# A change to a kernel

A Trainium2 kernel in raw Bass. Each change is traced through the code before it is run; then its result is given, and at the end why.

## The inputs

From the reference program:

~~~python
D_MODEL = 1024
BATCH = 1
SEQ = 256
DEPTH = 2
GRID_W = 64
CTX_LEN = 256
EPS = 1e-6
N_MOD = 6
HEAD_DIM = 64
N_Q_HEADS = 8
N_KV_HEADS = 2
Q_PER_KV = N_Q_HEADS // N_KV_HEADS
WINDOW = 128
ATTN_BLOCK = 128
BAND = 3 * ATTN_BLOCK
ROPE_BASE = 10000.0
FNET_GROUPS = 4
FNET_GROUP_DIM = 128
FNET_WIDTH = FNET_GROUPS * FNET_GROUP_DIM
HYENA_WIDTH = 512
HYENA_ORDER = 2
SHORT_CONV = 3
FILTER_EMB = 33
FILTER_BANDS = (FILTER_EMB - 1) // 2
FILTER_HIDDEN = 64
DECAY_TARGET = 1e-2
FAST_DECAY_PCT = 0.3
SLOW_DECAY_PCT = 1.5
ATTN_WIDTH = N_Q_HEADS * HEAD_DIM
KV_WIDTH = N_KV_HEADS * HEAD_DIM
N_BRANCHES = 3
Q_OFF = 0
K_OFF = Q_OFF + ATTN_WIDTH
V_OFF = K_OFF + KV_WIDTH
F_OFF = V_OFF + KV_WIDTH
H_OFF = F_OFF + FNET_WIDTH
G_OFF = H_OFF + (HYENA_ORDER + 1) * HYENA_WIDTH
IN_WIDTH = G_OFF + N_BRANCHES * D_MODEL
N_EXPERTS = 16
N_GROUPS = 4
EXPERTS_PER_GROUP = N_EXPERTS // N_GROUPS
TOP_K = 2
EXPERT_FF = 1024
EXPERT_BLOCK = 128
~~~

The reference program's inputs, by name, type and shape:

~~~text
x: float32 [1, 256, 1024]
c: float32 [1, 1024]
ctx: float32 [1, 256, 1024]
c_ctx: float32 [1024]
w_mod: float32 [2, 1024, 6144]
b_mod: float32 [2, 6144]
norm_mix: float32 [2, 1024]
norm_ffn: float32 [2, 1024]
w_in: float32 [2, 1024, 5888]
attn_sink: float32 [2, 8]
conv_w: float32 [2, 3, 1536]
conv_b: float32 [2, 1536]
filt_w1: float32 [2, 33, 64]
filt_b1: float32 [2, 64]
filt_freq: float32 [2, 64]
filt_w2: float32 [2, 64, 64]
filt_b2: float32 [2, 64]
filt_w3: float32 [2, 64, 2048]
hyena_bias: float32 [2, 2, 512]
w_branch_attn: float32 [2, 512, 1024]
w_branch_fnet: float32 [2, 512, 1024]
w_branch_hyena: float32 [2, 512, 1024]
w_out: float32 [2, 1024, 1024]
w_router: float32 [1024, 16]
b_router: float32 [16]
w_exp_gate: float32 [2, 16, 1024, 1024]
w_exp_up: float32 [2, 16, 1024, 1024]
w_exp_down: float32 [2, 16, 1024, 1024]
norm_final: float32 [1024]
~~~

## The kernel

This version passes the check below. Parts that the changes do not touch are left out, as marked.

~~~python
from contextlib import ExitStack
import concourse.bass as bass
from concourse import mybir
F32 = mybir.dt.float32
F32R = mybir.dt.float32r
I32 = mybir.dt.int32
ALU = mybir.AluOpType
ACT = mybir.ActivationFunctionType
AX = mybir.AxisListType
P = 128
D = 1024
KB = D // P
SEQ = 256
DEPTH = 2
# ... lines 15 to 20 left out
CH = 512
# ... lines 22 to 41 left out
C_EXP = C_MASK + 2 * 512
C_END = C_EXP + 64
# ... lines 44 to 49 stand in the diff
    return NH // NKV * g + (j ^ g)
def plan_jobs(l):
    T = tokens_of(l)
    S = list(range(len(T) // 2))
# ... lines 54 to 65 stand in the diff
        job("dve", "in", l, "kv", tb)
    for tb in T:
        job("act", "in", l, "f", tb)
    for tb in range(4):
        job("act", "kT", l, tb)
    for tb in T:
        job("act", "qT", l, tb)
    for s in S:
        for g in range(5):
            if g < 4:
                job("act", "fp", l, s, g)
# ... lines 77 to 95 left out
    for tb in T:
# ... lines 97 to 104 left out
    for tb in T:
        for half in range(2):
# ... lines 107 to 133 left out
def hybrid_kernel(nc, A, out):
# ... lines 135 to 144 left out
    DONE = {n: i + 1 for i, n in enumerate(order)}
    TAKEN, seen = {}, {"act": 0, "dve": 0}
    for n in order:
        seen[taker[n]] += 1
        TAKEN[n] = seen[taker[n]]
# ... lines 150 to 169 left out
        for key, _, _ in mix[n_mix:until]:
# ... lines 171 to 180 left out
    with ctx:
        def sb(name, shape, dt=F32):
            return ctx.enter_context(nc.sbuf_tensor(name, shape, dt))
        def sem(name):
            return ctx.enter_context(nc.semaphore(name))
# ... lines 186 to 191 left out
        hT = sb("hT", [P, KB, 512])
        work_at = -(-nc.sbuf_base // 32) * 32
        work = sb("work", [P, 8192])
        mixed_at = -(-nc.sbuf_base // 32) * 32
        mixed = sb("mixed", [P, 7168])
# ... lines 197 to 213 left out
        made_spectra = [spectra, mixed[:, 0:5120].rearrange("p (o b n) -> p o b n", o=2, b=5)]
# ... lines 215 to 221 left out
        w3 = [mixed[:, at:at + 1024].rearrange("p (o n) -> p o n", o=2) for at in (0, 6144)]
        decay = [t.rearrange("p (i n) -> p i n", i=2) for t in (mixed[:, 1024:2048], work[:, 6144:7168])]
# ... lines 224 to 230 stand in the diff
        B_bc = work[:, 2048:4096].rearrange("p (s n) -> p s n", s=2)
        G_bc = work[:, 4096:6144].rearrange("p (s n) -> p s n", s=2)
        hrow = work[:, 6144:8192].rearrange("p (i n) -> p i n", i=2)
        h2row = [hrow[:, 0, :], hrow[:, 1, :], mixed[:, 4096:5120], mixed[:, 5120:6144]]
        four = work[:, 0:1280]
        P_buf = work[:, 0:3120].rearrange("p (i g n) -> p i g n", i=3, g=2)
        PT = work[:, 3120:5168].rearrange("p (i g k n) -> p i g k n", i=2, g=2, k=4)
        inv_sum = work[:, 5632:6144].rearrange("p (i g n) -> p i g n", i=2, g=2)
        stage = work[:, 0:3072].rearrange("p (i j n) -> p i j n", i=2, j=3)
        Yspec = work[:, 0:4096].rearrange("p (s b n) -> p s b n", s=2, b=4)
        hy_tmp = work[:, 4096:5120].rearrange("p (i n) -> p i n", i=2)
        rope_tmp = work[:, 4096:5120].rearrange("p (i n) -> p i n", i=2)
        krow = work[:, 5120:5632].rearrange("p (t n) -> p t n", t=4)
        conv_w = [mixed[:, at:at + 2048].rearrange("p (j n) -> p j n", j=4) for at in (5120, 3072)]
        qrow = work[:, 6144:8192].rearrange("p (t n) -> p t n", t=4)
        got_a = lent(0, 4096).rearrange("p (i n) -> p i n", i=4)
        got_b = lent(4096, 4096).rearrange("p (i n) -> p i n", i=4)
# ... lines 248 to 257 left out
        hexp = mixed[:, 5120:6144].rearrange("p (i n) -> p i n", i=2)
# ... lines 259 to 299 left out
        w_tok = sb("w_tok", [P, 2, 4])
# ... lines 301 to 308 left out
        x_dram = nc.dram_tensor("x_dram", (P * 2, D), F32, kind="Internal").ap()
# ... lines 310 to 327 left out
        mm_done = sem("mm_done")
        act_took = sem("act_took")
        dve_took = sem("dve_took")
# ... lines 331 to 335 left out
        ab_loaded = sem("ab_loaded")
        g_loaded = sem("g_loaded")
        squared = sem("squared")
        scaled = sem("scaled")
        var_ready = sem("var_ready")
        root_ready = sem("root_ready")
        rows_ready = sem("rows_ready")
        filt_loaded = [sem(f"filt_loaded{i}") for i in range(DEPTH)]
        taps_loaded = [sem(f"taps_loaded{i}") for i in range(DEPTH)]
        four_loaded = sem("four_loaded")
        bias_loaded = sem("bias_loaded")
        sin_in = sem("sin_in")
# ... lines 348 to 354 stand in the diff
        hT_high = sem("hT_high")
        mT_high = sem("mT_high")
# ... lines 357 to 393 left out
        got_loaded = [sem(f"got_loaded{i}") for i in range(4)]
        got_ready = sem("got_ready")
        combined = sem("combined")
# ... lines 397 to 399 left out
        over = [{n: sem(f"over{l}_{n}") for n in ("w", "idx", "xs", "xt", "xe", "gu", "s", "h", "ht", "he", "d", "ys",
                                                  "st", "got", "pace")} for l in range(DEPTH)]
        ctx.enter_context(nc.allow_non_contiguous_dma(reason="small vectors laid along the partitions"))
# ... lines 403 to 409 stand in the diff
            at = 2048 if g else 4608
            return mixed[:, at:at + CH], mixed[:, at + CH:at + 2 * CH]
# ... lines 412 to 463 left out
        def _(sp):
            owner = [None] * N_RAW
            def wait_place(i):
                if owner[i] is not None:
                    sp.wait_ge(owner[i][0], owner[i][1])
            def conv_weights(l, c):
                if c == 2:
                    sp.wait_ge(conv_done, 3 * T_BEFORE[l] + len(tokens_of(l)))
                w, loaded = conv_w[c % 2], convw_loaded[c % 2]
                sp.dma_start(w[:, 0:3, :], A["conv_w"][l, :, c * HY:(c + 1) * HY].partition_broadcast(P)).then_inc(loaded, 16)
                sp.dma_start(w[:, 3, :], A["conv_b"][l, c * HY:(c + 1) * HY].partition_broadcast(P)).then_inc(loaded, 16)
            def conv_rows(l, c, s):
                i = 3 * T_BEFORE[l] + c * len(tokens_of(l)) + 2 * s
                for b in range(2):
                    sp.wait_ge(hp_stored[b], 16 * (i // 2 + 1))
                for tt in range(2):
                    if i >= 2:
                        sp.wait_ge(conv_done, i - 1)
                    for j in range(3):
                        r = tt * P + j
                        sp.dma_start(stage[:, i % 2, j, :], hp_dram[2 * l + s, r:r + P, c * HY:(c + 1) * HY])\
                            .then_inc(stage_loaded[i % 2], 16)
                    i += 1
            for dst, src in filter_weights(0):
                sp.dma_start(dst, src).then_inc(filt_loaded[0], 16)
            for u in range(KB):
                dst, loaded, _ = unit_at(u)
                sp.dma_start(dst, unit_src(u)).then_inc(loaded, 16)
                if u == 1:
                    for to, w in tap_weights(0):
                        sp.dma_start(to, w).then_inc(taps_loaded[0], 16)
                if u == 3:
                    sp.dma_start(const[:, :], A["k_const"]).then_inc(const_loaded, 16)
            owner[3] = (unit_used, 1)
            n = 0
            for l in range(DEPTH):
                until = layer_start[l + 1] if l + 1 < DEPTH else len(mix)
                while n < until:
                    key, src, last = mix[n]
# ... lines 503 to 508 left out
                    for half in range(2):
                        wait_place(2 * s + half)
                        part = slice(half * k2, (half + 1) * k2)
                        sp.dma_start(dst[:, part, :], src[:, part, :]).then_inc(slot_loaded[2 * s + half], 16)
# ... lines 513 to 516 left out
                    if key[0] == "in":
                        seqs = range(len(tokens_of(l)) // 2)
                        if key[2] == "x1":
                            sp.wait_ge(mm_done, DONE[("hT", l, 0, 0, 0)])
                            if l == 0:
                                sp.wait_ge(mod_stored, 64)
                                sp.wait_ge(zero_stored, 64)
                            conv_weights(l, 0)
                            for o in range(2):
                                sp.wait_ge(spec_stored[o], 16 * (l + 1))
# ... lines 527 to 535 left out
                def load(e, p):
                    i = position(e, p) % N_RAW
                    if isinstance(e, int) and e == 0 and p < N_RAW:
                        wait_place(i)
                        if i // 2 == 2:
                            sp.wait_ge(mm_done, DONE[("o", l, 1, tokens_of(l)[-1])])
                    else:
                        sp.wait_ge(lo_done, ready_at(e, p) + (l * PER_LAYER - N_RAW))
# ... lines 544 to 559 left out
                with sp.If(busiest > P):
# ... lines 561 to 573 left out
                    sp.wait_ge(o["d"], NE * OVER_BLOCKS[l])
            sp.wait_ge(final_ready, 1)
            sp.dma_start(out[0, 0:P, :], final_rows[:, 0, :]).then_inc(out_stored, 16)
            sp.wait_ge(final_ready, 2)
            sp.dma_start(out[0, P:2 * P, :], final_rows[:, 1, :]).then_inc(out_stored, 16)
            sp.wait_ge(out_stored, 32)
        @block.gpsimd
        def _(pool):
            def rows_of(l, j):
                return mod_dram[l, :, j, :].partition_broadcast(P)
# ... lines 584 to 627 left out
            pool.dma_start(B_bc, rows_of(0, 0)).then_inc(ab_loaded, 16)
            pool.dma_start(A_bc, rows_of(0, 1)).then_inc(ab_loaded, 16)
            def store_spectra(l):
                for o in range(2):
                    pool.wait_ge(dve_took, TAKEN[("fk", l, o, 4)])
                    pool.dma_start(spec_dram[l, :, o * 5 * HY:(o + 1) * 5 * HY],
                                   made_spectra[l][:, o, :, :].rearrange("p b n -> p (b n)")).then_inc(spec_stored[o], 16)
            store_spectra(0)
# ... lines 636 to 644 stand in the diff
                    pool.wait_ge(spec_stored[o], 16 * (l + 1))
                pool.dma_start(spectra.rearrange("p o b n -> p (o b n)"), spec_dram[l]).then_inc(spec_loaded, 16)
                u0, u1 = UNITS_BEFORE[l + 1], UNITS_BEFORE[l + 2]
                pool.wait_ge(mm_done, DONE[("qT", l, T[-1])])
                load_unit(l, u0)
                pool.wait_ge(mm_done, DONE[("fy", l, len(T) // 2 - 1, 3)])
                pool.dma_start(hy_bias, A["hyena_bias"][l].partition_broadcast(P)).then_inc(bias_loaded, 16)
                pool.wait_ge(mm_done, DONE[("pv", l, T[-1], NH // NKV - 1)])
                bias_rows(u0 // KB)
                pool.wait_ge(y_ready, 2 * (T_BEFORE[l] + len(T)))
                pool.wait_ge(mm_done, DONE[("c", l, 1, len(T) // 2 - 1, 1)])
                if l:
                    pool.dma_start(G_bc, rows_of(l, 2)).then_inc(g_loaded, 16)
                for u in range(u0 + 1, u1):
# ... lines 659 to 661 left out
                    if u > u0 + KB and u % KB == 3:
                        pool.wait_ge(mod_stored, 64 * (u // KB))
                        bias_rows(u // KB)
                        if l == 0 and u // KB == 2:
                            pool.dma_start(G_bc, rows_of(l, 2)).then_inc(g_loaded, 16)
                pool.wait_ge(mm_done, DONE[("g", l, 2, 1, T[-1])])
# ... lines 668 to 674 left out
                pool.dma_start(B_bc, rows_of(l, 3)).then_inc(ab_loaded, 16)
                pool.dma_start(A_bc, rows_of(l, 4)).then_inc(ab_loaded, 16)
                for k, tb in enumerate(T):
                    if k == len(T) - 1:
                        pool.wait_ge(dve_took, TAKEN[("o", l, 1, T[-1])])
                        pool.dma_start(G_bc, rows_of(l, 5)).then_inc(g_loaded, 16)
                    pool.wait_ge(rows_ready, ROWS_AT[l, 1] + k + 1)
                    pool.dma_start(h2_of[l][tb * P:(tb + 1) * P, :], h2row[k]).then_inc(h2_stored[k % 2], 16)
# ... lines 683 to 687 left out
                pool.wait_ge(scattered, 16 * 2 * (T_BEFORE[l] + len(T)))
# ... lines 689 to 693 left out
                for b in range(2):
                    pool.wait_ge(h2_stored[b], 16 * (T_BEFORE[l] + len(T)) // 2)
                if l + 1 < DEPTH:
                    pool.wait_ge(dve_took, TAKEN[("tot", l)])
# ... lines 698 to 716 left out
                pool.wait_ge(dve_took, TAKEN[("tot", l)])
# ... lines 718 to 737 left out
                for k, tb in enumerate(T):
                    for i2, got in ((0, got_a), (1, got_b)):
                        pool.indirect_dma_start(got[:, k, :], None, ys_dram[:, :],
                                                bass.IndirectOffsetOnAxis(ap=idx_tok[:, i2, tb:tb + 1], axis=0),
                                                bounds_check=P * NE - 1, oob_is_err=False).then_inc(got_loaded[k], 16)
                with pool.If(busiest > P):
                    for k, tb in enumerate(T):
                        pool.wait_ge(got_loaded[k], 32 * (l + 1))
                        for i2, got in ((0, got_a), (1, got_b)):
                            pool.indirect_dma_start(got[:, k, :], None, ys_over[l][:, :],
                                                    bass.IndirectOffsetOnAxis(ap=idx_beyond[:, i2, tb:tb + 1], axis=0),
                                                    bounds_check=P * m_over - 1, oob_is_err=False).then_inc(o["got"], 16)
                    pool.wait_ge(o["got"], 32 * len(T))
# ... lines 751 to 761 stand in the diff
        def _(act):
            took = [0]
            def take(name):
                assert taker[name] == "act" and TAKEN[name] == took[0] + 1, name
                took[0] += 1
                act.wait_ge(mm_done, DONE[name])
                return bank[(DONE[name] - 1) % N_BANK]
            act.dma_start(c_raw[:, 0, :], A["c"].rearrange("o (p k) -> p (o k)", p=P)).then_inc(c_loaded, 16)
            act.dma_start(c_raw[:, 1, :], A["c_ctx"].rearrange("(p k) -> p k", p=P)).then_inc(c_loaded, 16)
            for i, name in enumerate(("filt_b1", "filt_freq", "filt_b2")):
                for rows in (slice(0, 64), slice(64, P)):
                    act.dma_start(fcol[rows, :, i], A[name].rearrange("l h -> h l")).then_inc(fcol_loaded, 16)
            act.wait_ge(c_loaded, 32)
            nc.scalar.activation(c_act[:, :, :], c_raw[:, :, :].rearrange("p s k -> p k s"), ACT.Silu).then_inc(c_ready, 1)
# ... lines 776 to 788 stand in the diff
                nc.scalar.activation(stat[:, 2, at:at + nt], stat[:, 1, at:at + nt], ACT.Sqrt).then_inc(root_ready, 1)
            def split_high(key):
                c = SPLIT_NO[key]
                s, v = slot_at[key]
                for q in range(4):
# ... lines 794 to 796 left out
                    elif key[0] == "o" and key[2] == 1:
                        T = tokens_of(key[1])
                        act.wait_ge(dve_took, TAKEN[("b", key[1], 2, 1, T[min(q, len(T) - 1)])])
                    else:
                        if q < 3:
                            act.wait_ge(split_used, 3 * (c - 1) + q + 1)
                        else:
                            act.wait_ge(mm_done, DONE[SPLIT[c - 1][1]])
                    cols, n = quarter(key, q)
                    nc.scalar.activation(high_of(key, q)[:, 0:n], ring[:, cols], ACT.Copy).then_inc(split_hi, 1)
                    yield
            def high_parts(l, tb, half, name, out_sem):
                act.wait_ge(mm_done, DONE[name])
# ... lines 810 to 821 left out
            def filter_step(l, g):
# ... lines 823 to 826 left out
                if g in (2, 4):
                    o = g // 4
                    for tt in range(2):
                        act.wait_ge(dve_took, TAKEN[("f3", l, o, 1, tt)])
                        if o:
                            act.wait_ge(mm_done, DONE[("fn", l, 0)])
                        nc.scalar.activation(filt_abs[l][:, tt, :], filt_pm[l][:, 1, tt, :], ACT.Abs).then_inc(diff_abs, 1)
            for kind, *what in OPENING:
                if kind == "filter":
# ... lines 836 to 854 stand in the diff
                for c, name in enumerate(("v", "x1", "x2")):
                    ahead = split_high(("in", l, ("x1", "x2", "q")[c]))
                    begin, end = (len(T) - 1, len(T)) if c == 0 else (0, len(T) // 2)
                    for k, tb in enumerate(T):
                        if k == begin:
                            for _ in range(3):
                                next(ahead)
                        if k == end:
                            next(ahead)
# ... lines 864 to 869 left out
                        act.dma_start(hp_dram[2 * l + tb // 2, r:r + P, c * HY:(c + 1) * HY], hstage[:, i % 2, :])\
                            .then_inc(hp_stored[i % 2], 16)
# ... lines 872 to 877 stand in the diff
                ahead = split_high(("g", l, 0, 0))
                for _ in range(3):
                    next(ahead)
                act.wait_ge(conv_done, 3 * T_BEFORE[l] + 2 * len(T))
                for k, tb in enumerate(T):
                    if k == len(T) // 2:
                        next(ahead)
# ... lines 885 to 923 left out
                for br in range(3):
                    for n in range(2):
# ... lines 926 to 928 left out
                        if br and n == 0:
                            act.wait_ge(dve_took, TAKEN[("b", l, br - 1, 1, T[-1])])
# ... lines 931 to 934 left out
                        if n == 0:
                            w = len(T) * P
                            if br:
                                act.wait_ge(mm_done, DONE[("b", l, br - 1, 1, T[-1])])
                            else:
                                act.wait_ge(act_took, TAKEN[("yhT", l, T[-1])])
                                act.wait_ge(dve_took, TAKEN[("pv", l, T[-1], NH // NKV - 1)])
# ... lines 942 to 948 left out
                for tb in T:
                    for half in range(2):
                        high_parts(l, tb, half, ("mT", l, tb, half), mT_high)
                    for _ in range(4 // len(T)):
# ... lines 953 to 959 stand in the diff
                    if k >= 2:
                        logits(l, T[k - 2])
# ... lines 962 to 964 left out
                act.wait_ge(act_took, TAKEN[("r", l, T[-1])])
# ... lines 966 to 968 left out
                def high(e, p):
# ... lines 970 to 976 left out
                    if isinstance(e, int) and ready_at(e, p) <= N_SPLIT:
                        act.wait_ge(dve_took, TAKEN[("o", l, 1, T[-1])])
# ... lines 979 to 1061 left out
        def _(dve):
            steps = [0]
            took = [0]
            def link(ins):
                steps[0] += 1
                ins.then_inc(dve_step, 1)
                dve.wait_ge(dve_step, steps[0])
# ... lines 1069 to 1073 left out
            def TT(o, a, b, op):
                return nc.vector.tensor_tensor(o, a, b, op)
# ... lines 1076 to 1088 left out
            def hidden_layer(l, n):
# ... lines 1090 to 1094 left out
                nc.vector.tensor_scalar(h0, b[rows, 0:SEQ], fcol[rows, l, 2 * n:2 * n + 1], fcol[rows, l, 1:2],
                                        ALU.add, ALU.mult).then_inc(dve_took, 1)
# ... lines 1097 to 1107 left out
            def taps(l, o):
                if o:
                    dve.wait_ge(mm_done, DONE[("fk", l, 0, 4)])
                else:
                    dve.wait_ge(taps_loaded[l], 48)
                for sign in (1, 0):
                    for tt in range(2):
                        b = take(("f3", l, o, sign, tt))
                        TT(filt_pm[l][:, sign, tt, :], b[:, :], decay[l][:, tt, :], ALU.mult).then_inc(dve_took, 1)
                        dve.wait_ge(dve_took, took[0])
                for tt in range(2):
                    dve.wait_ge(diff_abs, 4 * l + 2 * o + tt + 1)
# ... lines 1120 to 1122 left out
                    TT(most_of, filt_pm[l][:, 0, tt, :], most_of, ALU.max).then_inc(abs_ready, 1)
            def tap_norm(l, o):
                b = take(("fn", l, o))
                nc.vector.reciprocal(rnorm[l], b[:, :]).then_inc(dve_took, 1)
                dve.wait_ge(dve_took, took[0])
            def tap_spectra(l, o):
                for k in range(5):
                    b = take(("fk", l, o, k))
                    TT(made_spectra[l][:, o, k, :], b[:, :], rnorm[l], ALU.mult).then_inc(dve_took, 1)
# ... lines 1132 to 1144 left out
            def inverse_rms(ph, at, nt, n=0):
                cols = slice(at, at + nt)
                s0, s1, s2, s3, s4 = (stat[:, i, cols] for i in range(5))
                dve.wait_ge(squared, SQUARES[ph] + at + nt)
                nc.vector.tensor_scalar(s1, s0, 1.0 / D, EPS, ALU.mult, ALU.add).then_inc(var_ready, 1)
                dve.wait_ge(root_ready, ROOTS[ph] + n + 1)
                link(nc.vector.reciprocal(s3, s2))
                link(TT(s4, s3, s3, ALU.mult))
                link(TT(s4, s4, s1, ALU.mult))
                link(nc.vector.tensor_scalar(s4, s4, -0.5, 1.5, ALU.mult, ALU.add))
                link(TT(s3, s3, s4, ALU.mult))
            def split_low(key):
                for q in range(4):
                    dve.wait_ge(split_hi, 4 * SPLIT_NO[key] + q + 1)
                    cols, n = quarter(key, q)
                    TT(m_lo[:, cols], ring[:, cols], high_of(key, q)[:, 0:n].bitcast(F32), ALU.subtract).then_inc(split_lo, 1)
                    yield
            link(nc.vector.memset(side[0:64, :], 1.0))
# ... lines 1163 to 1168 stand in the diff
            dve.wait_ge(small_loaded, N_SMALL)
            def low_parts(l, tb, half, name, lo, in_sem, v):
                b = take(name)
                dve.wait_ge(in_sem, v)
                TT(lo[:, tb, 4 * half:4 * half + 4, :], b[:, :].rearrange("p (k n) -> p k n", k=4),
# ... lines 1174 to 1201 stand in the diff
                sin = rope[:, tb, 2 * j + 1, :].rearrange("p (a b i) -> p a b i", a=2, b=2)
                t0 = rope_tmp[:, 0, 0:w].rearrange("p (h d) -> p h d", h=nh)
# ... lines 1204 to 1217 left out
            for l in range(DEPTH):
                T = tokens_of(l)
                nt = len(T)
                def convolve(c):
                    i = 3 * T_BEFORE[l] + c * nt
                    dve.wait_ge(convw_loaded[c % 2], 32 * ((2 * l + c // 2 if c % 2 == 0 else l) + 1))
                    for tb in T:
# ... lines 1225 to 1228 left out
                        link(TT(zt, st[:, 0, :], st[:, 1, :], ALU.add))
                        link(TT(zt, zt, st[:, 2, :], ALU.add))
                        TT(zt, zt, conv_w[c % 2][:, 3, :], ALU.add).then_inc(conv_done, 1)
                        i += 1
# ... lines 1233 to 1251 stand in the diff
                        dve.wait_ge(mm_done, DONE[("hT", l, 0, 3, 1)])
                    if tb < 2:
# ... lines 1254 to 1260 left out
                for c, name in ((1, "q"), (2, "kv")):
                    conv = convolve(c)
                    low = split_low(("in", l, name))
# ... lines 1264 to 1269 left out
                low = split_low(("in", l, "f"))
# ... lines 1271 to 1289 left out
                dve.wait_ge(mm_done, DONE[("fy", l, nt // 2 - 1, 3)])
                link(nc.vector.tensor_scalar(minus_sink, sink[:, l, :], -1.0, None, ALU.mult))
                def heads_of(a, j):
                    step = head_of(1, j) - head_of(0, j)
                    return a[:, j:j + step + 1:step]
                def row_sums(i):
                    dve.wait_ge(exp_done, 2 * (pb + i + 1))
                    link(nc.vector.reciprocal(inv_row[:, i % 4, :], row_sum[:, i % 4, :]))
                    if i >= 2:
                        dve.wait_ge(mm_done, DONE[("pt", l, *pairs[i - 2], 1)])
                    TT(inv_sum[:, i % 2, :, :], ident.unsqueeze(1).broadcast_to([P, NKV, P]),
                       inv_row[:, i % 4, :].unsqueeze(2).broadcast_to([P, NKV, P]), ALU.mult).then_inc(sum_ready, 1)
                for i in range(len(pairs) + 3):
                    if i < len(pairs):
                        tb, j = pairs[i]
                        nk = 512 if tb < 2 else 256
                        if i >= 3:
                            dve.wait_ge(mm_done, DONE[("pt", l, *pairs[i - 3], 1)])
                        link(nc.vector.tensor_copy(P_buf[:, i % 3, :, nk], heads_of(sink[:, l, :], j)))
                        m = mask[:, tb, :] if tb < 2 else mask[:, 0, 256:512]
                        for g in range(NKV):
                            b = take(("sc", l, tb, j, g))
                            nc.vector.tensor_tensor_reduce(P_buf[:, i % 3, g, 0:nk], b[:, 0:nk], m, 1.0, -3.0e38,
                                                           ALU.add, ALU.max, top[:, i % 4, g:g + 1]).then_inc(dve_took, 1)
# ... lines 1314 to 1359 left out
                for br in range(3):
# ... lines 1361 to 1374 left out
                    low = split_low(("g", l, br + 1, 0) if br < 2 else ("o", l, 0))
                    for n in range(2):
# ... lines 1377 to 1381 left out
                        for tb in T:
# ... lines 1383 to 1387 left out
                            gb = gate_buf[:, tb, n * CH:(n + 1) * CH]
# ... lines 1389 to 1401 left out
                low = split_low(("o", l, 1))
# ... lines 1403 to 1499 left out
                def low(e, p):
# ... lines 1501 to 1515 left out
                def hidden(e):
# ... lines 1517 to 1520 left out
                    for n in range(2):
                        TT(hexp[:, n, :], bank[3 + 2 * n][:, :], silu[:, n, :], ALU.mult).then_inc(h_done, 1)
                def low_of(bk, hi, lo, half, par, made, out_sem, v):
# ... lines 1524 to 1561 left out
                dve.wait_ge(dve_took, TAKEN[("tot", l)])
# ... lines 1563 to 1574 left out
                if l + 1 < DEPTH:
# ... lines 1576 to 1578 left out
                    for g in range(1, 6):
                        filter_step(l + 1, g)
# ... lines 1581 to 1594 stand in the diff
            dve.wait_ge(final_loaded, 16)
            for tb in range(2):
# ... lines 1597 to 1599 left out
        def _(pe):
            at = [0]
            def begin(*name):
                i = at[0]
                assert order[i] == name, (order[i], name)
                if i >= N_BANK:
                    old = order[i - N_BANK]
                    pe.wait_ge(act_took if taker[old] == "act" else dve_took, TAKEN[old])
# ... lines 1608 to 1634 left out
            def taps(l, o):
                pe.wait_ge(hid_ready, l + 1)
                pe.wait_ge(taps_loaded[l], 48)
                for sign in (1, 0):
                    for tt in range(2):
                        b = begin("f3", l, o, sign, tt)
                        mm(b[:, :], hid[:, 3 - sign, tt * P:(tt + 1) * P], w3[l][:, o, :], True, True).then_inc(mm_done, 1)
# ... lines 1642 to 1679 left out
            for l in range(DEPTH):
# ... lines 1681 to 1683 left out
                def turn_row(p, k, tb, row):
                    pe.wait_ge(rows_ready, ROWS_AT[l, p] + k + 1)
                    for half in range(2):
                        b = begin("hT", l, p, tb, half)
                        turn(b, row[:, half * 512:(half + 1) * 512], 4).then_inc(mm_done, 1)
                def part_products(b, lo, tb, key, q, last):
                    hi = high_of(key, q)
                    cols, n = quarter(key, q)
                    c = n // 2
                    for k in range(2):
                        kk = 2 * q + k
                        th, tl = hT_hi[:, kk, tb * P:(tb + 1) * P], lo[:, tb, kk, :]
                        wh = hi[:, k * c:(k + 1) * c]
                        wl = m_lo[:, cols.start + k * c:cols.start + (k + 1) * c]
                        mm(b[:, 0:c], th, wh, kk == 0, False)
                        mm(b[:, 0:c], th, wl, False, False)
                        ins = mm(b[:, 0:c], tl, wh, False, kk == KB - 1)
                    if q == 3:
                        ins.then_inc(mm_done, 1)
                    elif last:
                        ins.then_inc(split_used, 1)
                def project(key, names, tbs, lo=hT_lo, ready=None):
                    n0 = 4 * SPLIT_NO[key]
                    if ready is None:
                        banks = [begin(*n) for n in names]
                        for q in range(4):
                            pe.wait_ge(split_lo, n0 + q + 1)
                            for b, tb in zip(banks, tbs):
                                part_products(b, lo, tb, key, q, tb == tbs[-1])
                            if key[0] == "g":
                                ride(l, key[2], "g", 4 * key[3] + q)
                        return
                    for name, tb in zip(names, tbs):
                        pe.wait_ge(dve_took, TAKEN[ready(tb)])
# ... lines 1718 to 1732 stand in the diff
                    turn(b, krow[:, tb, :], 1).then_inc(mm_done, 1)
                for tb in T:
                    pe.wait_ge(dve_took, TAKEN[("in", l, "q", tb)])
# ... lines 1736 to 1738 left out
                pe.wait_ge(act_took, TAKEN[("in", l, "f", T[-1])])
                for s in range(nt // 2):
                    for g in range(5):
# ... lines 1742 to 1747 left out
                        if g > 0:
                            pe.wait_ge(act_took, TAKEN[("fp", l, s, g - 1)])
# ... lines 1750 to 1756 left out
                pe.wait_ge(act_took, TAKEN[("qT", l, T[-1])])
                for i in range(len(pairs) + 3):
# ... lines 1759 to 1775 left out
                    if i >= 3:
                        tb, j = pairs[i - 3]
                        kb = range(4) if tb < 2 else range(2, 4)
                        pe.wait_ge(act_took, TAKEN[("pt", l, tb, j, 1)])
# ... lines 1780 to 1787 left out
                pe.wait_ge(conv_done, 3 * (T_BEFORE[l] + nt))
                for o in range(2):
                    for s in range(nt // 2):
                        if o:
                            pe.wait_ge(y_ready, 2 * T_BEFORE[l] + 2 * (s + 1))
# ... lines 1793 to 1966 left out
def _constants():
# ... lines 1968 to 1996 left out
    for half, pos in ((0, t // 64), (1, t % 64)):
# ... lines 1998 to 2015 left out
    tt = pos / f32(255)
# ... lines 2017 to 2046 left out
~~~

## The check

Each version is built for the chip and then run in the instruction-level simulator with its race detector on. The run must end, and the outputs must be finite and agree with the reference within bounds. A version can fail by a data race, a semaphore race, a deadlock, NaN or inf, wrong values, a read of memory that it has not written, or a refusal by the build. The simulator fills memory that was never written with NaN and refuses most reads of bytes that still belong to an earlier tile.

## Change 1, to the kernel above

~~~diff
--- before.py
+++ after.py
@@ -44,6 +44,16 @@
 FR0, FR1, FI0, FI1, FIZ, FRN = range(6)
 def tokens_of(l):
     return [0, 1, 2, 3] if l < DEPTH - 1 else [0, 1]
+def late_rows(l):
+    return [tb for tb in range(4) if tb not in tokens_of(l)]
+def first_chunk(l):
+    T = tokens_of(l)
+    out = [("row", 0), ("row", 1)]
+    for tb in T:
+        out.append(("v", tb))
+        if tb + 2 in T:
+            out.append(("row", tb + 2))
+    return out
 def head_pairs(l):
     return [(tb, j) for tb in tokens_of(l) for j in range(NH // NKV)]
 def head_of(g, j):
@@ -54,12 +64,18 @@
     out = []
     def job(who, *name):
         out.append((name, who))
-    for tb in range(4):
-        for half in range(2):
-            job("dve", "hT", l, 0, tb, half)
-    for c in ("v", "x1", "x2"):
+    for step in first_chunk(l):
+        if step[0] == "row":
+            for half in range(2):
+                job("dve", "hT", l, 0, step[1], half)
+        else:
+            job("act", "in", l, "v", step[1])
+    for c in ("x1", "x2"):
         for tb in T:
             job("act", "in", l, c, tb)
+        for tb in late_rows(l) if c == "x1" else ():
+            for half in range(2):
+                job("dve", "hT", l, 0, tb, half)
     for tb in T:
         job("dve", "in", l, "q", tb)
     for tb in range(4):
@@ -224,7 +240,7 @@
         feats = [mixed[0:33, 2304:2560], work[0:33, 7168:7424]]
         w1 = [mixed[0:33, 2048:2112], work[0:33, 7424:7488]]
         w2 = [mixed[0:64, 2112:2240], work[0:64, 7488:7616]]
-        rnorm = [mixed[:, 2560:3072], work[:, 0:512]]
+        rnorm = [mixed[:, 2560:3072], mixed[:, 5120:5632]]
         zero_i = mixed[:, 2240:2240 + ROWS_PER_PART].bitcast(I32)
         zeros = mixed[0:4, 5632:5632 + 3 * HY]
         A_bc = work[:, 0:2048].rearrange("p (s n) -> p s n", s=2)
@@ -348,7 +364,7 @@
         spec_stored = [sem(f"spec_stored{i}") for i in range(2)]
         spec_loaded = sem("spec_loaded")
         x_loaded = sem("x_loaded")
-        x_stored = sem("x_stored")
+        x_stored = [sem(f"x_stored{i}") for i in range(2)]
         split_hi = sem("split_hi")
         split_lo = sem("split_lo")
         split_used = sem("split_used")
@@ -403,7 +419,7 @@
         block = ctx.enter_context(nc.Block())
         T_BEFORE = [0, 4]
         SQUARES = [0, 4, 8, 12, 14]
-        ROOTS = [0, 1, 5, 6, 8]
+        ROOTS = [0, 1, 5, 7, 9]
         ROWS_AT = {(0, 0): 0, (0, 1): 4, (1, 0): 8, (1, 1): 12}
         N_SMALL = 16 * 4
         def group_stage(g):
@@ -636,9 +652,6 @@
             for l in range(DEPTH):
                 T = tokens_of(l)
                 Lb = NE * l
-                if l > 0:
-                    pool.dma_start(B_bc, rows_of(l, 0)).then_inc(ab_loaded, 16)
-                    pool.dma_start(A_bc, rows_of(l, 1)).then_inc(ab_loaded, 16)
                 pool.wait_ge(conv_done, 3 * (T_BEFORE[l] + len(T)))
                 pool.dma_start(four, A["k_four"]).then_inc(four_loaded, 16)
                 for o in range(2):
@@ -751,11 +764,14 @@
                 nc.gpsimd.tensor_tensor(pace, pace, pace, ALU.subtract).then_inc(got_ready, 1)
                 pool.wait_ge(got_ready, l + 1)
                 if l + 1 < DEPTH:
+                    pool.dma_start(B_bc, rows_of(l + 1, 0)).then_inc(ab_loaded, 16)
+                    pool.dma_start(A_bc, rows_of(l + 1, 1)).then_inc(ab_loaded, 16)
                     for tb in range(2):
                         pool.wait_ge(combined, tb + 1)
-                        pool.dma_start(x_dram[tb * P:(tb + 1) * P, :], x[:, tb, :]).then_inc(x_stored, 16)
+                        pool.dma_start(x_dram[tb * P:(tb + 1) * P, :], x[:, tb, :]).then_inc(x_stored[tb], 16)
                     store_spectra(l + 1)
-                    pool.wait_ge(x_stored, 32)
+                    for tb in range(2):
+                        pool.wait_ge(x_stored[tb], 16)
             pool.dma_start(final_w, A["norm_final"].partition_broadcast(P)).then_inc(final_loaded, 16)
             pool.wait_ge(final_loaded, 16)
         @block.scalar
@@ -776,13 +792,12 @@
             def squares(ph, tbs, ready):
                 for k, tb in enumerate(tbs):
                     ready(k)
-                    dump = [hexp.rearrange("p i n -> p (i n)")] if ph == 2 else [hrow[:, i, :] for i in range(2)]
+                    dump = [hrow[:, i, :] for i in range(2)]
                     if k >= len(dump):
                         act.wait_ge(squared, SQUARES[ph] + k + 1 - len(dump))
                     nc.scalar.activation(dump[k % len(dump)], x[:, tb, :], ACT.Square,
                                          accum_out=stat[:, 0, k:k + 1]).then_inc(squared, 1)
-            def square_of(ph, k, tb):
-                out = h2row[k]
+            def square_of(ph, k, tb, out):
                 nc.scalar.activation(out, x[:, tb, :], ACT.Square, accum_out=stat[:, 0, k:k + 1]).then_inc(squared, 1)
             def root(ph, at, nt, n=0):
                 act.wait_ge(var_ready, ROOTS[ph] + n + 1)
@@ -836,19 +851,26 @@
                     filter_step(*what)
                     if what == [0, 4]:
                         squares(0, range(4), lambda k: act.wait_ge(x_loaded, 32))
+                        root(0, 0, 4)
                     if what == [0, 6]:
                         for _ in split_high(("in", 0, "v")):
                             pass
-            root(0, 0, 4)
             for l in range(DEPTH):
                 T = tokens_of(l)
                 Lb = NE * l
                 if l:
-                    squares(2 * l, range(4), lambda k: act.wait_ge(combined, T_BEFORE[l - 1] + k + 1))
-                    root(2 * l, 0, 4)
-                for tb in range(4):
+                    squares(2 * l, range(2), lambda k: act.wait_ge(combined, T_BEFORE[l - 1] + k + 1))
+                    root(2 * l, 0, 2)
+                def rows_high(tb):
                     for half in range(2):
                         high_parts(l, tb, half, ("hT", l, 0, tb, half), hT_high)
+                for tb in T:
+                    rows_high(tb)
+                for k, tb in enumerate(late_rows(l)):
+                    act.wait_ge(combined, T_BEFORE[l - 1] + tb + 1)
+                    square_of(2 * l, tb, tb, got_b[:, tb, :])
+                    if k:
+                        root(2 * l, tb - 1, 2, 1)
                 i = 3 * T_BEFORE[l]
                 if l == 0:
                     act.wait_ge(spec_stored[0], 16)
@@ -872,6 +894,9 @@
                         i += 1
                     for _ in ahead:
                         pass
+                    if c == 1:
+                        for tb in late_rows(l):
+                            rows_high(tb)
                 for name in ("kv", "f"):
                     for _ in split_high(("in", l, name)):
                         pass
@@ -953,7 +978,7 @@
                         next(ahead)
                 for k, tb in enumerate(T):
                     act.wait_ge(dve_took, TAKEN[("o", l, 1, tb)])
-                    square_of(2 * l + 1, k, tb)
+                    square_of(2 * l + 1, k, tb, h2row[k])
                     root(2 * l + 1, k, 1, k)
                     if k:
                         transposed(l, T[k - 1])
@@ -1163,6 +1188,8 @@
             link(nc.vector.memset(side[64:P, :], -1.0))
             for kind, *what in OPENING:
                 if kind == "filter":
+                    if what == [0, 5]:
+                        inverse_rms(0, 0, 4)
                     filter_step(*what)
                 elif kind == "group":
                     modulation(*what)
@@ -1174,28 +1201,43 @@
                    hT_hi[:, 4 * half:4 * half + 4, tb * P:(tb + 1) * P].bitcast(F32), ALU.subtract).then_inc(dve_took, 1)
             def low_rows(l, tb):
                 if l and tb < 2:
-                    dve.wait_ge(x_stored, 16 * (tb + 1))
+                    dve.wait_ge(x_stored[tb], 16)
                 for half in range(2):
                     low_parts(l, tb, half, ("hT", l, 0, tb, half), hT_lo, hT_high, 8 * l + 2 * tb + half + 1)
             def modulated(row, k, tb):
                 link(nc.vector.scalar_tensor_tensor(out=row, in0=x[:, tb, :], scalar=stat[:, 3, k:k + 1],
                                                     in1=A_bc[:, tb // 2, :], op0=ALU.mult, op1=ALU.mult))
                 TT(row, row, B_bc[:, tb // 2, :], ALU.add).then_inc(rows_ready, 1)
-            def norm(l):
+            def first_norm(l):
                 ph = 2 * l
-                inverse_rms(ph, 0, 4)
+                if l:
+                    inverse_rms(ph, 0, 2)
                 dve.wait_ge(ab_loaded, 32 * (ph + 1))
-                for tb in range(4):
+                T = tokens_of(l)
+                for tb in T:
                     if tb >= 2:
                         dve.wait_ge(mm_done, DONE[("hT", l, 0, tb - 2, 1)])
                     modulated(hrow[:, tb % 2, :], tb, tb)
                     if l == 0 and tb == 1:
                         for _ in split_low(("in", 0, "v")):
                             pass
-                    if tb >= 2:
-                        low_rows(l, tb - 2)
-                low_rows(l, 2)
-                low_rows(l, 3)
+                    if tb:
+                        low_rows(l, tb - 1)
+                low_rows(l, T[-1])
+            def late_norm(l):
+                inverse_rms(2 * l, 2, 2, 1)
+                for tb in late_rows(l):
+                    dve.wait_ge(mm_done, DONE[("hT", l, 0, tb - 2, 1)])
+                    modulated(hrow[:, tb % 2, :], tb, tb)
+            def combine(l, k, tb):
+                dve.wait_ge(got_loaded[k], 32 * (l + 1))
+                dve.wait_ge(scaled, T_BEFORE[l] + k + 1)
+                ga, gb = got_a[:, k, :], got_b[:, k, :]
+                link(nc.vector.scalar_tensor_tensor(out=gb, in0=gb, scalar=w_tok[:, 1, k:k + 1], in1=ga,
+                                                    op0=ALU.mult, op1=ALU.add))
+                link(TT(gb, gb, G_bc[:, tb // 2, :], ALU.mult))
+                TT(x[:, tb, :], x[:, tb, :], gb, ALU.add).then_inc(combined, 1)
+                dve.wait_ge(combined, T_BEFORE[l] + k + 1)
             def rotate(src, tb, nh, j, dst):
                 w = nh * HD
                 cos = rope[:, tb, 2 * j, :].unsqueeze(1).broadcast_to([P, nh, HD])
@@ -1233,19 +1275,27 @@
                         dve.wait_ge(conv_done, i)
                         yield
                 Lb = NE * l
-                norm(l)
+                first_norm(l)
+                for tb in late_rows(l):
+                    combine(l - 1, tb, tb)
                 conv = convolve(0)
                 low = split_low(("in", l, "x1"))
                 for _ in range(3):
                     next(low)
+                if late_rows(l):
+                    next(low)
+                    late_norm(l)
                 next(conv)
-                next(low)
+                if not late_rows(l):
+                    next(low)
                 next(conv)
                 low = split_low(("in", l, "x2"))
                 for _ in conv:
                     next(low)
                 for _ in low:
                     pass
+                for tb in late_rows(l):
+                    low_rows(l, tb)
                 def query(k, tb):
                     b = take(("in", l, "q", tb))
                     if k == 0:
@@ -1581,14 +1631,8 @@
                 dve.wait_ge(g_loaded, 16 * (2 * l + 2))
                 dve.wait_ge(got_ready, l + 1)
                 for k, tb in enumerate(T):
-                    dve.wait_ge(got_loaded[k], 32 * (l + 1))
-                    dve.wait_ge(scaled, T_BEFORE[l] + k + 1)
-                    ga, gb = got_a[:, k, :], got_b[:, k, :]
-                    link(nc.vector.scalar_tensor_tensor(out=gb, in0=gb, scalar=w_tok[:, 1, k:k + 1], in1=ga,
-                                                        op0=ALU.mult, op1=ALU.add))
-                    link(TT(gb, gb, G_bc[:, tb // 2, :], ALU.mult))
-                    TT(x[:, tb, :], x[:, tb, :], gb, ALU.add).then_inc(combined, 1)
-                    dve.wait_ge(combined, T_BEFORE[l] + k + 1)
+                    if l + 1 == DEPTH or tb not in late_rows(l + 1):
+                        combine(l, k, tb)
                 if l + 1 < DEPTH:
                     filter_step(l + 1, 6)
             inverse_rms(4, 0, 2)
@@ -1718,15 +1762,20 @@
                         b = begin(*name)
                         for q in range(4):
                             pe.wait_ge(split_lo, n0 + q + 1)
-                            part_products(b, lo, tb, key, q, tb == tbs[-1])
-                for tb in range(4):
-                    turn_row(0, tb, tb, hrow[:, tb % 2, :])
-                for c in ("v", "x1", "x2", "q", "kv", "f"):
+                            part_products(b, lo, tb, key, q, tb == T[-1])
+                for kind, tb in first_chunk(l):
+                    if kind == "row":
+                        turn_row(0, tb, tb, hrow[:, tb % 2, :])
+                    else:
+                        project(("in", l, "v"), [("in", l, "v", tb)], [tb], ready=lambda tb: ("hT", l, 0, tb, 1))
+                for c in ("x1", "x2", "q", "kv", "f"):
                     tbs = range(4) if c == "kv" else T
+                    if c == "kv":
+                        pe.wait_ge(dve_took, TAKEN[("hT", l, 0, 3, 1)])
+                    project(("in", l, c), [("in", l, c, tb) for tb in tbs], tbs)
                     if c == "x1":
-                        pe.wait_ge(dve_took, TAKEN[("hT", l, 0, 3, 1)])
-                    project(("in", l, c), [("in", l, c, tb) for tb in tbs], tbs,
-                            ready=(lambda tb: ("hT", l, 0, tb, 1)) if c == "v" else None)
+                        for tb in late_rows(l):
+                            turn_row(0, tb, tb, hrow[:, tb % 2, :])
                 for tb in range(4):
                     pe.wait_ge(dve_took, TAKEN[("in", l, "kv", tb)])
                     b = begin("kT", l, tb)
~~~

### Trace

1. Diff inventory, in order.
- `late_rows`, `first_chunk`: job order. Layer 0 is row0, row1, v0, row2, v1, row3, v2, v3. Layer 1 is row0, row1, v0, v1.
- `plan_jobs`: layer 1 gets hT rows 2 and 3 after x1. This alters `DONE`, `TAKEN` and banks.
- `rnorm[1]`: from work[0:512] to mixed[5120:5632].
- `x_stored`: now two semaphores. `ROOTS` becomes [0, 1, 5, 7, 9].
- Pool: the A_bc/B_bc loads of layer 1 move up behind `got_ready`.
- ACT: `squares` dumps only to hrow, `square_of` gets `out`, `root(0, 0, 4)` moves into the opening, and a late squares/root block and late `rows_high` are added.
- DVE: `inverse_rms(0, 0, 4)` moves into the opening; `first_norm`, `late_norm` and `combine` are added, and rows 2 and 3 are combined inside layer 1.
- PE: v products interleave with row turns, late turns follow x1, and the hT wait moves to kv.

2. Layer 0 bank order. Row0 and row1 take four places, v0 one, row2 two, v1 one: eight in all, if `N_BANK` is 8 (its line is left out). Row3 then needs row0's places, freed by DVE in `low_rows(0, 0)`. DVE runs modulated(0), modulated(1), the v low split, low_rows(0), modulated(2), low_rows(1), modulated(3), low_rows(2), low_rows(3). PE needs only hT row 0 taken and `split_lo` for v0. If `N_BANK` is 8, the first x1 product needs v0's bank from ACT, which takes it after `rows_high(3)`; that needs PE's row3 turn, already ahead of x1. No cycle is seen in layer 0.

3. `split_used` with single-tile calls. v is called with `[tb]`, so `tbs[-1]` would mark every call; the new test `tb == T[-1]` increments three times, at v3 in layer 0 and v1 in layer 1. ACT waits for `3 * (c - 1) + q + 1`. The count is kept.

4. Root counts. Phase 0 has one root, phase 1 has four (`root(2 * l + 1, k, 1, k)`), phase 2 now two, phase 3 two. The bases are 0, 1, 5, 7, 9, as in the new table. The late root waits for `var_ready` at 5 + 1 + 1 = 7. The late `squared` wait is 8 + 2 + 2 = 12: two from `squares(2, range(2))`, two from `square_of`. The numbers agree.

5. `x_stored` and `ab_loaded`. Each x_stored semaphore gets one DMA's 16, and `dve.wait_ge(x_stored[tb], 16)` needs the whole of it. Layer 1 waits for ab_loaded 96: 64 from layer 0's two phases and 32 from the moved pair. The count closes.

6. `rnorm[1]` in mixed[5120:5632] overlaps hexp and conv_w[0]. SP reloads conv_w[0] only after `DONE[("hT", 1, 0, 0, 0)]`, a turn of a row that DVE writes after `filter_step(l + 1, 6)`, the last spectra step. That side is ordered. The last reader of hexp stands in lines left out.

7. Can layer 1's start proceed? DVE, in program order:
- `first_norm(1)`: `inverse_rms(2, 0, 2)` raises `var_ready` to 6, then rows 0 and 1 and their low parts.
- `combine(0, 2, 2)` and `combine(0, 3, 3)` raise `combined` to 3 and 4.
- `low = split_low(("in", l, "x1"))`, then `for _ in range(3): next(low)`, then, as late rows exist, another `next(low)`.
- `late_norm(l)`, which starts with `inverse_rms(2 * l, 2, 2, 1)` and raises `var_ready` to 7.

Each `next(low)` first emits `dve.wait_ge(split_hi, 4 * SPLIT_NO[key] + q + 1)` for key x1 of layer 1. With S = 4 * SPLIT_NO of that key, these are S + 1 to S + 4, all before var_ready reaches 7.

8. Who raises `split_hi` to S + 1? ACT, in layer 1:
- `squares(2, range(2), ...)` and `root(2, 0, 2)`, which waits for var_ready 6: met.
- `rows_high(0)` and `rows_high(1)`: met by PE's turns.
- Late loop: tb = 2 waits for combined 3 and squares; tb = 3 waits for combined 4 and squares, then k = 1 calls `root(2 * l, tb - 1, 2, 1)`, whose first line is `act.wait_ge(var_ready, ROOTS[ph] + n + 1)`, that is, 7.
- Only after that comes `for c, name in enumerate(("v", "x1", "x2"))` with `ahead = split_high(("in", l, ("x1", "x2", "q")[c]))`; its `next(ahead)` calls emit the x1 high parts.

9. Is this a closed cycle? ACT waits at var_ready 7 before its first x1 `split_hi` increment. DVE waits at split_hi S + 1 before its seventh `var_ready` increment. The generator bodies emit at `next`, so making `ahead` later on ACT hoists nothing, and the split numbered before x1 (v of layer 1) covers only counts up to S. Another engine raising `split_hi` would break the cycle, but the printed increment is the ACT copy in `split_high`, and the x1 call stands in the c = 0 turn. Could `var_ready` reach 7 earlier? Step 4 counts one per `inverse_rms` call: 1 + 4 + 1 = 6 before `late_norm`. Neither side can advance. The Trainium skill's page on PSUM says the ScalarE and VectorE queues are strict FIFO, so neither later instruction passes its blocked wait.

10. Layer 0 by contrast: `late_rows(0)` is empty, ACT has no late root, and `late_norm` is not called, so this cycle exists only in layer 1. The moved opening root is also sound in shape: ACT squares and waits in `root` after step [0, 4], and DVE calls `inverse_rms(0, 0, 4)` before step [0, 5], needing only those squares.

11. A remaining place: A_bc and B_bc are work[0:4096], and stage is work[0:3072]. `late_norm` reads A_bc[:, 1, :], bytes of work[1024:2048], while `conv_rows(1, 0, 0)` writes work[0:1536] after `hp_stored`. ACT's v takes no longer follow the row 3 turn in layer 1, so the printed waits do not order that DMA behind the late rows. SP's lines around the call are left out. The DMA would need ACT past the v loop, which step 9 shows is never reached, so this possible race cannot be met first.

12. Another open place: got_a and got_b come from `lent`, whose backing is left out, and are read by the late `combine` after the rows of layer 1 have begun. Nothing can be concluded there.

13. Weighing: the ACT/DVE cycle between `var_ready` 7 and `split_hi` S + 1 is certain on every schedule and needs no hidden value. The stage overlap lies behind it, and the `lent` and hexp questions are only possible. The forecast is that layer 0 completes and the run stops at the start of layer 1, ACT in the late `root` and DVE in the first x1 `split_low`.

Verdict before the run: it deadlocks (chance of passing: 3 in 100).

### Result

The version deadlocked.

~~~text
DeadlockException: Deadlock detected!
simulate(): machine quiescent with 51 timeline(s) still parked — deadlock:
  core 0 I-10784: parked on SemWait { wait: SyncWait { sync_type: semaphore, id: 153, ant_name: Some("split_lo"), wait_mode: sem_ge_imm, wait_value: Some(73), wait_reg: None }, receive_overhead_ns: 29 }
  core 0 I-1080
~~~

## Trying a fix

Step 9 found this cycle. The printed `split_lo` waits are PE's in `project`; 73 = 4 * 18 + 1 is likely layer 1's first x1 quarter. The message is cut at `core 0 I-1080`. Repair: `late_norm` before x1's split; ACT waits for its rows, closing step 11's overlap.

~~~diff
--- before.py
+++ after.py
@@ -872,4 +872,6 @@
                     if k:
                         root(2 * l, tb - 1, 2, 1)
+                if late_rows(l):
+                    act.wait_ge(rows_ready, ROWS_AT[l, 0] + 4)
                 i = 3 * T_BEFORE[l]
                 if l == 0:
@@ -1279,4 +1281,6 @@
                 for tb in late_rows(l):
                     combine(l - 1, tb, tb)
+                if late_rows(l):
+                    late_norm(l)
                 conv = convolve(0)
                 low = split_low(("in", l, "x1"))
@@ -1285,5 +1289,4 @@
                 if late_rows(l):
                     next(low)
-                    late_norm(l)
                 next(conv)
                 if not late_rows(l):
~~~

`late_norm` now needs only ACT's late root and the turns of rows 0 and 1, so `var_ready` reaches 7 and `rows_ready` 8 + 4 = 12 without any x1 part. ACT then stores v, and the stage DMA follows through `hp_stored`. The new wait cannot close a cycle among printed lines. Left-out aliases of `lent`, `hexp` and the weight places, which the deadlock may have hidden, remain the main risk. Chance of passing: 66 in 100.

The patched version passed the check.

The pass shows that nothing blocked in this run once `late_norm` precedes x1's split; it was not run on a chip. The cycle is cured. ACT's `rows_ready` wait was never tested alone, and it orders more than step 11's overlap asks: v's takes and x1's high parts wait too, where holding SP's fill of `stage` would do. The change's placing of `late_norm` behind x1's split is given up. Split 18 as x1 was a guess, marked likely.

## Why change 1 failed

The rule is in the code: each engine runs its instructions in program order and stops at an unmet wait. Before the change, `squares` and `root(2 * l, 0, 4)` on ACT and `norm(l)` on DVE handled all four rows ahead of the first x1 part on either engine, so no split stood between the two sides of that exchange. The same semaphore waits would hang a chip (not run).

The trace in hindsight. The forecast before the first run was right, for the real cause. Steps 7 to 9 decided it. Step 2 rested on the unseen `N_BANK`; steps 6 and 12 left hexp and `lent` open, and the patched version's pass shows no fault there in this build without printing their lines. Step 11's stage overlap was never met in the failing run. That step gives its range too small: the loop `for tt in range(2)` in `conv_rows` fills both places of `stage`, so the call writes work[0:3072], and the bytes of A_bc[:, 1, :] lie in both places. In the patched version ACT waits for `rows_ready` at 8 + 4 = 12 before it takes v, so the late rows have read A_bc before `hp_stored` lets SP fill `stage`.

To carry over. When a change adds a two-way exchange between two in-order engines, list on each engine what it must pass before its own increment. Check above all whether a generator's steps now stand before that increment on one side and behind the matching wait on the other.
